# A change to a kernel

A Trainium2 kernel in Tile for eight cores. Each change is traced through the code before it is run; then its result is given, and at the end why.

## The inputs

From the reference program:

~~~python
D_MODEL = 1024
BATCH = 1
SEQ = 1024
DEPTH = 2
HEAD_DIM = 64
A_HEADS = 4
A_QK = 2 * HEAD_DIM
A_V = 2 * HEAD_DIM
A_WIDTH = A_HEADS * A_V
B_HEADS = 8
B_DIM = HEAD_DIM
B_WIDTH = B_HEADS * B_DIM
DILATED_BRANCHES = ((128, 1), (512, 4), (2048, 16))
ATTN_BLOCK = 128
EVEN_IN = 2 * A_HEADS * A_QK + A_WIDTH + 3 * B_WIDTH
C_HEADS = 4
C_DK = D_MODEL // 2 // C_HEADS
C_DV = D_MODEL // C_HEADS
C_GATE_RANK = 16
C_TAU = 16.0
C_CHUNK = 64
ODD_IN = 2 * C_HEADS * C_DK + 2 * C_HEADS * C_DV + C_GATE_RANK
FFN_HIDDEN = -(-8 * D_MODEL // (3 * 256)) * 256
N_EVEN = (DEPTH + 1) // 2
N_ODD = DEPTH // 2
EPS = 1e-6
kernel_name = "hybrid_diffattn_dilated_gla_block"
f32 = jnp.float32
_drawn_inputs = setup_float32
def setup_float32(seed: int = 0) -> dict:
    key = jax.random.key(0)
    ks = jax.random.split(key, 20)
    def w(k, shape, fan_in, gain=1.0):
        return jax.random.normal(k, shape, f32) * (gain * fan_in ** -0.5)
    return {
        "x": jax.random.normal(ks[0], (BATCH, SEQ, D_MODEL), f32),
        "c": jax.random.normal(ks[1], (BATCH, D_MODEL), f32),
        "ada_w": w(ks[2], (DEPTH, D_MODEL, 6 * D_MODEL), D_MODEL, 0.5),
        "ada_b": 0.01 * jax.random.normal(ks[3], (DEPTH, 6 * D_MODEL), f32),
        "norm_g": 1.0 + 0.02 * jax.random.normal(ks[4], (DEPTH, 4, D_MODEL), f32),
        "ev_w_in": w(ks[5], (N_EVEN, D_MODEL, EVEN_IN), D_MODEL),
        "ev_lambda": 0.1 * jax.random.normal(ks[6], (N_EVEN, 4, HEAD_DIM), f32),
        "ev_subln_g": 1.0 + 0.02 * jax.random.normal(ks[7], (N_EVEN, A_V), f32),
        "ev_w_out": w(ks[8], (N_EVEN, A_WIDTH + B_WIDTH, D_MODEL), A_WIDTH + B_WIDTH),
        "od_w_in": w(ks[9], (N_ODD, D_MODEL, ODD_IN), D_MODEL),
        "od_w_g2": w(ks[10], (N_ODD, C_GATE_RANK, C_HEADS * C_DK), C_GATE_RANK),
        "od_b_g2": 0.1 * jax.random.normal(ks[11], (N_ODD, C_HEADS * C_DK), f32),
        "od_head_g": 1.0 + 0.02 * jax.random.normal(ks[12], (N_ODD, C_DV), f32),
        "od_w_out": w(ks[13], (N_ODD, C_HEADS * C_DV, D_MODEL), C_HEADS * C_DV),
        "ffn_w_gate": w(ks[14], (DEPTH, D_MODEL, FFN_HIDDEN), D_MODEL),
        "ffn_w_up": w(ks[15], (DEPTH, D_MODEL, FFN_HIDDEN), D_MODEL),
        "ffn_w_down": w(ks[16], (DEPTH, FFN_HIDDEN, D_MODEL), FFN_HIDDEN),
    }
def setup_float32(seed=0):
    import zlib
    import numpy as np
    out = dict(_drawn_inputs(seed))
    spreads = {}
    factors = {}
    for name, (base, spread) in spreads.items():
        noise = np.random.default_rng([zlib.crc32(name.encode()), seed]).standard_normal(out[name].shape)
        drawn = base * np.exp(spread * noise) if base else spread * noise
        out[name] = __import__('jax').numpy.asarray(drawn.astype(out[name].dtype))
    for name, factor in factors.items():
        out[name] = (out[name] * factor).astype(out[name].dtype)
    return out
def setup_inputs():
    return {k: jnp.asarray(v).astype(jnp.bfloat16) for k, v in setup_float32(0).items()}
~~~

## The kernel

This version passes the check below. Parts that the changes do not touch are left out, as marked.

~~~python
import functools
import math
import numpy as np
from concourse import bass, mybir
from concourse.libnrt import (
    TRN2_NUM_CORES_PER_NODE,
    PhysicalAddress,
    get_dma_mask_from_physical,
    logical_to_physical_core_id,
)
from concourse.kernels.custom_comms.operand import DstId, remote_transfer
NODE = TRN2_NUM_CORES_PER_NODE
BF = mybir.dt.bfloat16
F32 = mybir.dt.float32
ACT = mybir.ActivationFunctionType
ALU = mybir.AluOpType
AX = mybir.AxisListType
GR = [list(range(8))]
EPS = 1e-6
D = 1024
HID = 1408
MT = HID // 128
NEG = -1.0e30
EXP_SET = "natural_log_exp_and_others"
SILU_SET = "silu_and_others"
LAM_INIT = 0.8 - 0.6 * math.exp(0.0)
def input_shard_spec():
    return {
        "ffn_w_gate": (None, None, "hbm"),
        "ffn_w_up": (None, None, "hbm"),
        "ffn_w_down": (None, "hbm", None),
        "od_w_out": (None, "hbm", None),
        "od_w_g2": (None, None, "hbm"),
        "od_b_g2": (None, "hbm"),
    }
@functools.cache
def phys_of(par):
    return [logical_to_physical_core_id(lg, par, trn_type="TRN2") for lg in range(NODE)]
def arms(tc):
    n = NODE if phys_of(0) == phys_of(1) else 4 * NODE
    for arm in tc.SwitchCoreId([mybir.EngineType.Pool], n=n):
        ph = phys_of(arm.node_id_4 & 1)
        lg = arm.logical % NODE
        base = lg - lg % 8
        yield lg % 8, ph[lg], [ph[base + i] for i in range(8)]
# ... lines 46 to 48 left out
    for pd, dst, src in sorted(items, key=lambda it: bin(get_dma_mask_from_physical(ps, it[0])).count("1")):
# ... lines 50 to 58 left out
def exchange(tc, shared, plan_of, total, per):
    with tc.collective(replica_groups=GR, shared_outs=shared, sems=1, alternate_barrier_sems=True) as cc:
        for r, ps, ph in arms(tc):
            items = [(ph[q], dst, src) for q, dst, src in plan_of(r)]
            cc.remote_dma_fused(sends(cc.sems[0].sem, ps, items, per))
        cc.wait_inc(cc.sems[0], total, acquire=shared)
def bcast(tc, dst, src, **kw):
    with tc.collective(replica_groups=GR, shared_outs=[dst], sems=1) as cc:
        inc = cc.remote_dma_broadcast_einops(dst, src, remote_sem=cc.sems[0], **kw)
        cc.wait_inc(cc.sems[0], inc, acquire=[dst])
# ... lines 69 to 74 left out
    core = np.zeros((8, 8), np.float32)
    for r in range(8):
        core[r, 0] = -(2.0 ** (-2.0 * (r // 2 + 1)))
        core[r, 1] = -(2.0 ** (-1.0 * (r + 1)))
        for q in range(3):
            core[r, 2 + q] = 1.0 if q < r // 2 else 0.0
        core[r, 5] = r % 2
        core[r, 6] = 1 - r % 2
# ... lines 83 to 95 left out
def kernel(tc, ins, outs):
    nc = tc.nc
    out = outs[0]
    x_in = ins["x"][0]
    V, S, G, T = nc.vector, nc.scalar, nc.gpsimd, nc.tensor
    mb_np, core_np, u_np, m_np = const_arrays()
    mb_d = nc.inline_tensor(mb_np, name="mb_tab")
    core_d = nc.inline_tensor(core_np, name="core_tab")
    u_d = nc.inline_tensor(u_np, name="u_tab")
    m_d = nc.inline_tensor(m_np, name="m_tab")
    id_d = nc.inline_tensor(np.eye(128, dtype=np.float32), name="id_tab")
    pid = nc.partition_id()
    par = pid % 2
    from contextlib import ExitStack
    with ExitStack() as es:
        pp = es.enter_context(tc.sbuf_pool(name="persist", bufs=1))
        ps = es.enter_context(tc.psum_pool(name="psum", bufs=1))
        def PA(name, dt=F32):
            return ps.tile([128, 1024], F32, name=name, tag="A", bufs=2)
        def PB(name, shape=(128, 512), dt=F32):
            return ps.tile(list(shape), dt, name=name, tag="B", bufs=4)
        def load(dst, src, eng=None):
            return (eng or nc.sync).dma_start(out=dst, in_=src)
        ident_f = pp.tile([128, 128], F32, name="ident_f")
        ident = pp.tile([128, 128], BF, name="ident")
        tri = pp.tile([128, 128], F32, name="tri")
        U4 = pp.tile([128, 512], BF, name="U4")
        core = pp.tile([128, 8], F32, name="core")
        cols = pp.tile([128, 72], F32, name="cols")
        mods = pp.tile([128, 2, 48], F32, name="mods")
        wg0 = pp.tile([128, 8, HID], BF, name="wg", tag="wg")
        wu0 = pp.tile([128, 8, HID], BF, name="wu", tag="wu")
        wd0 = pp.tile([128, MT, D], BF, name="wd", tag="wd")
        x_f = pp.tile([128, D], F32, name="x_f")
        x_b = pp.tile([128, D], BF, name="x_b")
        t_row = pp.tile([128, D], F32, name="t_row")
        A_row = [pp.tile([128, D], BF, name=f"A_row{i}") for i in range(2)]
        junk = pp.tile([128, D], BF, name="junk")
        diag = pp.tile([128, 128], BF, name="diag")
        hT_own = pp.tile([128, 8, 128], BF, name="hT_own")
        one1 = pp.tile([1, 1], BF, name="one1")
        epst = pp.tile([128, 1], F32, name="epst")
        def preload(which):
            tc.keep_in_program_order(S.preload_act_table_set(which))
# ... lines 140 to 142 left out
        def gate(dst, dep):
            V.tensor_copy(dst[0:1], dep[0:1])
        def rstd2(ssq, name):
            b_ = pp.tile([128, 1], F32, name=name + "b", tag="rs_b", bufs=2)
            r = pp.tile([128, 1], F32, name=name, tag="rs_r", bufs=2)
            S.activation(b_[:], ssq[:, 1:2], ACT.Identity, scale=1.0 / D, bias=epst[:, 0:1])
            S.activation(r[:], ssq[:, 0:1], ACT.Ln, scale=1.0 / D, bias=b_[:, 0:1])
            S.activation(r[:], r[:], ACT.Exp, scale=-0.5)
            return r
# ... lines 152 to 164 left out
        def post_norm(yh, arow, name, stats=True):
            ssq = pp.tile([128, 2], F32, name=name + "ssq", tag="ssq2", bufs=2)
            hs = [slice(0, 512), slice(512, 1024)]
            for h in range(2):
                S.activation(junk[:, hs[h]], yh[h][:], ACT.Square, accum_out=ssq[:, h:h + 1])
            for h in (1, 0):
                V.tensor_tensor(t_row[:, hs[h]], yh[h][:], arow[:, hs[h]], ALU.mult)
            r = rstd2(ssq, name + "r")
            ssx = pp.tile([128, 2], F32, name=name + "ssx", tag="ssx", bufs=2)
            for h in range(2):
                V.scalar_tensor_tensor(x_b[:, hs[h]], t_row[:, hs[h]], r[:, 0:1], x_f[:, hs[h]], ALU.mult, ALU.add)
                if stats:
                    S.activation(junk[:, hs[h]], x_b[:, hs[h]], ACT.Square, accum_out=ssx[:, h:h + 1])
            state["r"] = r
            return ssx
        def x_update():
            V.scalar_tensor_tensor(x_f[:], t_row[:], state["r"][:, 0:1], x_f[:], ALU.mult, ALU.add)
        def row_bcast(dst, colv, name):
            cb = pp.tile([128, 8], BF, name=name + "cb", tag="cb", bufs=2)
            V.tensor_copy(cb[:], colv)
            for hf in range(2):
                p = PB(f"{name}{hf}", (128, 4, 128))
                for c in range(4):
                    T.matmul(p[:, c, :], cb[:, hf * 4 + c:hf * 4 + c + 1].to_broadcast([128, 128]), ident[:], start=True, stop=True)
                (V.tensor_copy if hf else S.copy)(dst[:, hf * 512:(hf + 1) * 512], p[:].rearrange("p c t -> p (c t)"))
        def ffn(layer, g, u, d, arow, sp, ssx, last, after=None):
            gcol = sp.tile([128, 8], F32, name=f"gcol{layer}")
            h_par = sp.tile([128, 8, 128], BF, name=f"hpar{layer}")
# ... lines 193 to 201 left out
            for hi, h in enumerate((hT_own, h_par)):
                act = sp.tile([128, MT, 128], BF, name=f"act{layer}{hi}")
                acts.append(act)
                for m0 in range(0, MT, 4):
# ... lines 206 to 213 left out
                    sg = sp.tile([128, 512], F32, name=f"sg{layer}{hi}{m0}", tag="sg", bufs=2)
# ... lines 215 to 217 left out
            dsend = sp.tile([128, D], BF, name=f"dsend{layer}")
            drecv = sp.tile([128, D], BF, name=f"drecv{layer}")
# ... lines 220 to 234 left out
        q1 = p1.enter_context(tc.sbuf_pool(name="ph1", bufs=1))
        cT = q1.tile([128, 8], BF, name="cT")
        load(cT[:], ins["c"][0].rearrange("(p j) -> p j", j=8))
        xb = q1.tile([128, 8, D], BF, name="xb", tag="xb")
        def load_x(t):
            load(xb[:, t:t + 1], x_in[t * 128:(t + 1) * 128].rearrange("(b p) d -> p b d", p=128))
        load_x(0)
        load_x(1)
        ada_a = q1.tile([128, 8, 256], BF, name="ada_a")
        load(ada_a[:], ins["ada_w"][0].rearrange("(p j) n -> p j n", j=8)[:, :, bass.ds(pid * 256, 256)])
        adab = q1.tile([1, 1536], BF, name="adab")
        load(adab[:, 0:256], ins["ada_b"][0:1, bass.ds(pid * 256, 256)])
        load(x_b[:], x_in[bass.ds(pid * 128, 128), :])
        load(ident_f[:], id_d[:, :])
        load_x(2)
        load(core[:], core_d[bass.ds(pid, 1), :].to_broadcast([128, 8]))
        wq = q1.tile([128, 8, 449], BF, name="wq")
        V.memset(wq[:, :, 384:385], 0.0)
        win = ins["ev_w_in"][0].rearrange("(c p) n -> p c n", p=128)
        hd2 = (pid // 2) * 128
        def load_wq(o, base, wd_):
            load(wq[:, :, o:o + wd_], win[:, :, bass.ds(base, wd_)])
        load_wq(0, 0 + pid * 64, 64)
        load_wq(64, 1536 + pid * 64, 64)
        load_wq(128, 512 + pid * 64, 64)
        load_wq(192, 2048 + pid * 64, 64)
        rows = q1.tile([72, 128], F32, name="rows")
        rows_b = q1.tile([72, 128], BF, name="rows_b")
        V.memset(rows_b[:], 0.0)
        TB = q1.tile([128, 1024], F32, name="TB")
        TA = q1.tile([128, 1024], F32, name="TA")
        lamr = q1.tile([128, 4, 64], BF, name="lamr")
        U4f = q1.tile([128, 512], F32, name="U4f", tag="sn", bufs=3)
        lp = q1.tile([128, 2, 64], F32, name="lp")
        ls = q1.tile([128, 2], F32, name="ls")
        nlam = q1.tile([128, 1], F32, name="nlam")
        G.iota(TA[:], pattern=[[-1, 1024]], base=896, channel_multiplier=1, allow_small_or_imprecise_dtypes=True)
        V.tensor_copy(ident[:], ident_f[:])
        ce = q1.tile([128, 8], F32, name="ce")
        cs = q1.tile([128, 8], BF, name="cs")
        S.activation(ce[:], cT[:], ACT.Exp, scale=-1.0)
        V.tensor_scalar(ce[:], ce[:], 1.0, None, ALU.add)
        V.reciprocal(ce[:], ce[:])
        V.tensor_tensor(cs[:], ce[:], cT[:], ALU.mult)
        def mod_cols(pm, i0, a, b0, n):
            for m in range(n):
                for j in range(8):
                    T.matmul(pm[:, i0 + m:i0 + m + 1], a[:, j, m * 128:(m + 1) * 128], cs[:, j:j + 1], start=j == 0, stop=False)
                T.matmul(pm[:, i0 + m:i0 + m + 1], adab[0:1, b0 + m * 128:b0 + (m + 1) * 128], one1[:], start=False, stop=True)
        pm0 = PB("pm0")
        mod_cols(pm0, 0, ada_a, 0, 2)
        mr0 = q1.tile([128, 8, 3], F32, name="mr0")
        ms0 = q1.tile([128, 3], F32, name="ms0")
        S.activation(junk[:], x_b[:], ACT.Square, accum_out=ms0[:, 2:3])
        V.tensor_copy(ms0[:, 0:2], pm0[:, 0:2])
        bcast(tc, mr0[:], ms0[:], repeat="R p f -> S p R f")
        for t in range(3, 8):
            gate(xb[:, t, 0:1], ms0[:, 0:1])
            load_x(t)
        load(rows_b[0:64, :], ins["norm_g"].rearrange("l i (c p) -> (l i c) p", p=128))
        load(rows_b[64:65, :], ins["ev_subln_g"][:, :])
        load(rows_b[65:67, :], ins["od_head_g"][0].rearrange("(c p) -> c p", p=128))
        load_wq(256, 1024 + hd2, 128)
        load_wq(385, 2560 + pid * 64, 64)
        load(TB[:], mb_d[:, :])
        load(lamr[:], ins["ev_lambda"][:, :, :].to_broadcast([128, 4, 64]))
        load(adab[:, 256:768], ins["ada_b"][0:1, bass.ds(2048 + pid * 512, 512)])
        load(adab[:, 768:1536], ins["ada_b"][1:2, bass.ds(pid * 768, 768)])
        load(tri[:], m_d[:, :])
        load(U4f[:], u_d[:, :])
        V.tensor_copy(mods[:, 0, 0:16].rearrange("p (r f) -> p r f", r=8), mr0[:, :, 0:2])
        tbx = q1.tile([128, 1024], F32, name="tbx", tag="sn", bufs=3)
        G.tensor_scalar(tbx[:], TA[:], core[:, 1:2], None, ALU.mult)
        G.tensor_scalar(TA[:], TA[:], core[:, 0:1], None, ALU.mult)
        G.affine_select(out=TA[:], in_=TA[:], pattern=[[-1, 1024]], compare_op=ALU.is_ge, fill=NEG, base=896, channel_multiplier=1)
        G.tensor_tensor(TB[:], TB[:], tbx[:], ALU.add)
        ssq8 = q1.tile([128, 8], F32, name="ssq8")
        lr8 = q1.tile([128, 8], F32, name="lr8")
        r8 = q1.tile([128, 8], F32, name="r8")
        h1T = q1.tile([128, 8, 1024], BF, name="h1T")
        for t in range(8):
            if t < 3:
                jv = q1.tile([128, D], BF, name=f"jv{t}", tag="p", bufs=3)
                if t == 1:
                    S.activation(jv[:], xb[:, t, :], ACT.Square, accum_out=ssq8[:, t:t + 1])
                else:
                    V.tensor_tensor_reduce(jv[:], xb[:, t, :], xb[:, t, :], 1.0, 0.0, ALU.mult, ALU.add, ssq8[:, t:t + 1])
                S.activation(lr8[:, t:t + 1], ssq8[:, t:t + 1], ACT.Ln, scale=1.0 / D, bias=epst[:, 0:1])
                S.activation(r8[:, t:t + 1], lr8[:, t:t + 1], ACT.Exp, scale=-0.5)
            elif t == 3:
                S.activation(lr8[:, 3:8], mr0[:, 3:8, 2], ACT.Ln, scale=1.0 / D, bias=epst[:, 0:1])
                S.activation(r8[:, 3:8], lr8[:, 3:8], ACT.Exp, scale=-0.5)
            dg = q1.tile([128, 128], BF, name=f"dg{t}", tag="dg", bufs=3)
            V.tensor_scalar(dg[:], ident[:], r8[:, t:t + 1], None, ALU.mult)
            for hf in range(2):
                p = PB(f"h1p{t}{hf}", (128, 4, 128))
                for c in range(4):
                    T.matmul(p[:, c, :], xb[:, t, (hf * 4 + c) * 128:(hf * 4 + c + 1) * 128], dg[:], start=True, stop=True)
                if hf:
                    V.tensor_copy(h1T[:, 4:8, t * 128:(t + 1) * 128], p[:])
                else:
                    S.copy(h1T[:, 0:4, t * 128:(t + 1) * 128], p[:])
        V.tensor_copy(rows[:], rows_b[:])
        pr = PB("prows")
        T.transpose(pr[:, 0:72], rows[:], ident_f[0:72, 0:72])
        V.tensor_copy(cols[:], pr[:, 0:72])
        a1 = q1.tile([128, 8], F32, name="a1")
        shb = q1.tile([128, 8], BF, name="shb")
        V.scalar_tensor_tensor(a1[:], mods[:, 0, 8:16], 1.0, cols[:, 0:8], ALU.add, ALU.mult)
        V.tensor_copy(shb[:], mods[:, 0, 0:8])
        qkb = q1.tile([128, 2], F32, name="qkb")
        vb = q1.tile([128, 193], F32, name="vb")
        pb1 = PB("pb1")
        for i in range(2):
            for k in range(8):
                T.matmul(pb1[:, i:i + 1], wq[:, k, i * 128:(i + 1) * 128], shb[:, k:k + 1], start=k == 0, stop=k == 7)
        V.tensor_scalar(qkb[:, 0:1], pb1[:, 0:1], 0.125, None, ALU.mult)
        V.tensor_copy(qkb[:, 1:2], pb1[:, 1:2])
        for k in range(8):
            V.tensor_scalar(wq[:, k, 0:256], wq[:, k, 0:256], a1[:, k:k + 1], None, ALU.mult)
        qT = q1.tile([128, 1024], BF, name="qT")
        kT = q1.tile([128, 1024], BF, name="kT")
        vs = q1.tile([128, 8, 193], BF, name="vs")
        def proj_qk0(n):
            for i, (dst, o, sc) in enumerate(((qT, 0, 0.125), (kT, 128, 1.0))):
                p = PB(f"qk{o}{n}")
                for k in range(8):
                    T.matmul(p[:], wq[:, k, o:o + 128], h1T[:, k, n * 512:(n + 1) * 512], start=k == 0, stop=k == 7)
                S.activation(dst[:, n * 512:(n + 1) * 512], p[:], ACT.Identity, bias=qkb[:, i:i + 1], scale=sc)
        def v_prep():
            pb2 = PB("pb2")
            for k in range(8):
                T.matmul(pb2[:, 0:193], shb[:, k:k + 1].to_broadcast([128, 128]), wq[:, k, 256:449], start=k == 0, stop=k == 7)
            V.tensor_copy(vb[:], pb2[:, 0:193])
            V.memset(vb[:, 128:129], 1.0)
            for k in range(8):
                V.tensor_scalar(wq[:, k, 256:449], wq[:, k, 256:449], a1[:, k:k + 1], None, ALU.mult)
        def proj_v0(t):
            p = PB(f"vp{t}", (128, 2, 193))
            for i in range(2):
                for k in range(8):
                    T.matmul(p[:, i, :], h1T[:, k, (t + i) * 128:(t + i + 1) * 128], wq[:, k, 256:449], start=k == 0, stop=k == 7)
            V.tensor_tensor(vs[:, t:t + 2, :], p[:], vb[:].unsqueeze(1).to_broadcast([128, 2, 193]), ALU.add)
        V.tensor_copy(U4[:], U4f[:])
        wo0 = q1.tile([128, 8, D], BF, name="wo0")
        ada_r = q1.tile([128, 8, 1280], BF, name="ada_r", tag="xb")
        load(ada_r[:, :, 0:512], ins["ada_w"][0].rearrange("(p j) n -> p j n", j=8)[:, :, bass.ds(2048 + pid * 512, 512)])
        load(ada_r[:, :, 512:1280], ins["ada_w"][1].rearrange("(p j) n -> p j n", j=8)[:, :, bass.ds(pid * 768, 768)])
        gate(wo0[:, 0, 0:1], shb[:, 0:1])
        load(wo0[:], ins["ev_w_out"][0].rearrange("(c p) n -> p c n", p=128))
        for a in range(0, 8, 2):
            gate(wg0[:, a, 0:1], shb[:, 0:1])
            load(wg0[:, a:a + 2], ins["ffn_w_gate"][0, a * 128:(a + 2) * 128].rearrange("(c p) n -> p c n", p=128))
        for a in range(0, 8, 2):
            gate(wu0[:, a, 0:1], shb[:, 0:1])
            load(wu0[:, a:a + 2], ins["ffn_w_up"][0, a * 128:(a + 2) * 128].rearrange("(c p) n -> p c n", p=128))
        o_send = q1.tile([128, 8, 192], BF, name="o_send")
        o_recv = q1.tile([128, 8, 192], BF, name="o_recv")
        items = [(qb, hd) for qb in range(7, -1, -1) for hd in range(2)]
        heads = ((0, TA, 0, 128, 128, 0), (64, TB, 128, 64, 0, 128))
        live = {}
        def att_scores(i):
            qb, hd = items[i]
            hb, tab = heads[hd][:2]
            nk = (qb + 1) * 128
            sp_ = PA(f"s{qb}{hb}")
            for n0 in range(0, nk, 512):
                n1 = min(n0 + 512, nk)
                T.matmul(sp_[:, n0:n1], qT[hb:hb + 64, qb * 128:(qb + 1) * 128], kT[hb:hb + 64, n0:n1], start=True, stop=True)
            sn = t_row if i % 5 == 3 else x_f if i % 5 == 4 else q1.tile([128, 1024], F32, name=f"sn{qb}{hb}", tag="sn", bufs=3)
            nm = q1.tile([128, 1], F32, name=f"nm{qb}{hb}", tag="nm", bufs=4)
            V.tensor_tensor_reduce(sn[:, :nk], sp_[:, :nk], tab[:, 896 - qb * 128:1024], -1.0, 3.0e38, ALU.add, ALU.min, nm[:])
            pr_ = junk if i % 4 == 3 else q1.tile([128, 1024], BF, name=f"p{qb}{hb}", tag="p", bufs=3)
            S.activation(pr_[:, :nk], sn[:, :nk], ACT.Exp, bias=nm[:], scale=-1.0)
            live[i] = pr_
        def att_flip(i):
            qb, hd = items[i]
            pr_ = live[i]
            ptp = PB(f"ptp{qb}{hd}", (128, 8, 128), BF)
            for b in range(qb + 1):
                T.transpose(ptp[:, b, :], pr_[:, b * 128:(b + 1) * 128], ident[:])
            pt = q1.tile([128, 8, 128], BF, name=f"pt{qb}{hd}", tag="pt", bufs=3)
            if hd and qb % 2:
                V.tensor_copy(pt[:, :qb + 1, :], ptp[:, :qb + 1, :])
            else:
                S.copy(pt[:, :qb + 1, :], ptp[:, :qb + 1, :])
            live[i] = pt
        def att_out(i):
            qb, hd = items[i]
            pt = live.pop(i)
            _, _, vo, vw, dc, oo = heads[hd]
            po = PB(f"po{qb}{hd}", (128, 130))
            for b in range(qb + 1):
                T.matmul(po[:, 0:vw + 1], pt[:, b, :], vs[:, b, vo:vo + vw + 1], start=b == 0, stop=b == qb)
            rc = q1.tile([128, 1], F32, name=f"rc{qb}{hd}", tag="rc", bufs=4)
            V.reciprocal(rc[:], po[:, dc:dc + 1])
            v0 = 0 if dc else 1
            V.tensor_scalar(o_send[:, qb, oo:oo + vw], po[:, v0:v0 + vw], rc[:, 0:1], None, ALU.mult)
        rowL1 = [pp.tile([128, D], BF, name=f"rowL1{i}") for i in range(2)]
        gtmp = q1.tile([128, 8], F32, name="gtmp")
        sub_c = pp.tile([128, 1], F32, name="sub_c")
        def make_row(l, which, dst):
            V.scalar_tensor_tensor(gtmp[:], mods[:, l, 16 + 24 * which:24 + 24 * which], 1.0,
                                   cols[:, l * 32 + 8 + 16 * which:l * 32 + 16 + 16 * which], ALU.add, ALU.mult)
            row_bcast(dst[:], gtmp[:], f"rb{l}{which}")
        ms1 = q1.tile([128, 10], F32, name="ms1")
        mr1 = q1.tile([128, 8, 10], F32, name="mr1")
        def mods_rest(m):
            pm1 = PB(f"pm1{m}")
            for i in range(m, m + 2):
                for j in range(8):
                    T.matmul(pm1[:, i:i + 1], ada_r[:, j, i * 128:(i + 1) * 128], cs[:, j:j + 1], start=j == 0, stop=False)
                T.matmul(pm1[:, i:i + 1], adab[0:1, 256 + i * 128:256 + (i + 1) * 128], one1[:], start=False, stop=True)
            V.tensor_copy(ms1[:, m:m + 2], pm1[:, m:m + 2])
        N_ = len(items)
        with tc.manual_schedule(engines={mybir.EngineType.PE}):
            proj_qk0(0)
            proj_qk0(1)
            att_scores(0)
            att_scores(1)
            v_prep()
            proj_v0(0)
            proj_v0(2)
            att_scores(2)
            proj_v0(4)
            proj_v0(6)
            att_flip(0)
            for s_ in range(5):
                att_scores(s_ + 3)
                att_flip(s_ + 1)
                att_out(s_)
                mods_rest(2 * s_)
        bcast(tc, mr1[:], ms1[:], repeat="R p f -> S p R f")
        with tc.manual_schedule(engines={mybir.EngineType.PE}):
            for s_ in range(5, N_):
                if s_ + 3 < N_:
                    att_scores(s_ + 3)
                if s_ + 1 < N_:
                    att_flip(s_ + 1)
                att_out(s_)
                if s_ == 12:
# ... lines 476 to 490 left out
        ya = q1.tile([128, 4, 128], BF, name="ya", tag="sn", bufs=3)
        s4 = q1.tile([128, 4], F32, name="s4")
        yb = q1.tile([128, 8, 128], BF, name="yb", tag="p", bufs=3)
        yT = q1.tile([128, 8, 128], BF, name="yT", tag="pt", bufs=3)
# ... lines 495 to 509 left out
        py = [PB(f"py{n}") for n in range(2)]
# ... lines 511 to 524 left out
        od = q2.tile([128, 8, 1552], BF, name="od")
        wo1 = q2.tile([128, 4, D], BF, name="wo1")
        wg1 = q2.tile([128, 8, HID], BF, name="wg1")
        wg2b = q2.tile([17, 256], BF, name="wg2b")
# ... lines 529 to 543 left out
        wu1 = pp.tile([128, 8, HID], BF, name="wu1", tag="wu")
        wd1 = pp.tile([128, MT, D], BF, name="wd1", tag="wd")
        with tc.sbuf_pool(name="gla", bufs=1) as g:
            gcol = g.tile([128, 8], F32, name="gcolo")
            V.scalar_tensor_tensor(gcol[:], mods[:, 1, 8:16], 1.0, cols[:, 32:40], ALU.add, ALU.mult)
            norm_T(ssx, gcol, mods[:, 1, 0:8], lambda c: hT_own[:, c, :], "o1")
            h_par = g.tile([128, 8, 128], BF, name="hpo")
            exchange(tc, [h_par[:]], lambda r: [(r ^ 1, h_par[:], hT_own[:])], 16, 16)
            hs = (hT_own, h_par)
            glT = g.tile([32, 2, 128], BF, name="glT")
# ... lines 554 to 556 left out
            az = g.tile([128, 2, 256], F32, name="az")
            la = g.tile([128, 2, 256], BF, name="la")
            gq = g.tile([128, 2, 2, 128], BF, name="gq")
            gk = g.tile([128, 2, 2, 128], BF, name="gk")
            gv = g.tile([128, 2, 512], BF, name="gv")
            sr = g.tile([128, 2, 512], F32, name="sr")
            pqk = {}
            def gates(s_):
                for k in range(8):
                    T.matmul(pgl[0:16, s_, :], od[:, k, 1536:1552], hs[s_][:, k, :], start=k == 0, stop=k == 7)
                V.tensor_copy(glT[0:16, s_, :], pgl[0:16, s_, :])
                T.matmul(pz[:, s_, :], glT[0:17, s_, :], wg2b[:], start=True, stop=True)
                S.activation(az[:, s_, :], pz[:, s_, :], ACT.Abs)
                S.activation(az[:, s_, :], az[:, s_, :], ACT.Exp, scale=-1.0)
                S.activation(az[:, s_, :], az[:, s_, :], ACT.Ln, bias=1.0)
                V.scalar_tensor_tensor(la[:, s_, :], pz[:, s_, :], 0.0, az[:, s_, :], ALU.min, ALU.subtract)
            def proj_qk(nm_, s_, o, dst, sc):
                p = PB(f"p{nm_}{s_}", (128, 2, 128))
                for h in range(2):
                    for k in range(8):
                        T.matmul(p[:, h, :], od[:, k, o + h * 128:o + (h + 1) * 128], hs[s_][:, k, :], start=k == 0, stop=k == 7)
                V.tensor_scalar(dst[:, :, s_, :], p[:], sc, None, ALU.mult)
            def proj_v(s_):
                p = PB(f"pv{s_}")
                for k in range(8):
                    T.matmul(p[:], hs[s_][:, k, :], od[:, k, 512:1024], start=k == 0, stop=k == 7)
                V.tensor_copy(gv[:, s_, :], p[:])
            def proj_r(s_):
                p = PB(f"prr{s_}")
                for k in range(8):
                    T.matmul(p[:], hs[s_][:, k, :], od[:, k, 1024:1536], start=k == 0, stop=k == 7)
                S.activation(sr[:, s_, :], p[:], ACT.Silu)
# ... lines 589 to 598 left out
            E = g.tile([128, 2, 2, 5, 128], BF, name="E")
            Dk = g.tile([128, 2, 2], F32, name="Dk")
            cD = g.tile([128, 2, 2], F32, name="cD")
            aD = g.tile([128, 2, 2], F32, name="aD")
            D1 = g.tile([128, 2, 2], F32, name="D1")
            kE = g.tile([128, 2, 2, 128], BF, name="kE")
            kn = g.tile([128, 2, 2, 128], BF, name="kn")
            LS = g.tile([128, 514], BF, name="LS")
            LR = g.tile([128, 4, 514], BF, name="LR")
            G.memset(LR[:], 0.0)
            pb = []
            for h in range(2):
                p = ps.tile([128, 2, 4, 128], F32, name=f"pb{h}", tag="A", bufs=2)
# ... lines 612 to 632 left out
            def state_plan(r):
                return [(q, LR[:, r // 2], LS[:]) for q in range(8) if q % 2 == r % 2 and q != r]
# ... lines 635 to 647 left out
            qB = g.tile([128, 2, 2, 128], BF, name="qB")
            qt = g.tile([128, 2, 2, 128], BF, name="qt")
            kt = g.tile([128, 2, 2, 128], BF, name="kt")
            kU = g.tile([128, 2, 2, 128], BF, name="kU")
            ko = g.tile([128, 2, 2, 64], BF, name="ko")
            qo = g.tile([128, 2, 2, 64], BF, name="qo")
# ... lines 654 to 659 left out
            at = g.tile([128, 2, 2, 128], BF, name="at")
            ax = g.tile([128, 2, 2, 128], BF, name="ax")
# ... lines 662 to 682 left out
            am = g.tile([128, 3, 2, 2], F32, name="am")
            fD = g.tile([128, 2, 2], F32, name="fD")
# ... lines 685 to 690 left out
            ss = g.tile([128, 2, 2], F32, name="ss")
            ro = g.tile([128, 2, 2], F32, name="ro")
            go = g.tile([128, 2, 512], BF, name="go")
            gT = g.tile([128, 2, 4, 128], BF, name="gT")
            dsend = g.tile([128, D], BF, name="dsendo")
            drecv = g.tile([128, D], BF, name="drecvo")
            yo = []
            for s_ in (1, 0):
                for q in (2, 1, 0):
                    for h in range(2):
                        qc = g.tile([128, 128], BF, name=f"qc{s_}{q}{h}", tag="qc", bufs=6)
# ... lines 702 to 728 left out
        with tc.sbuf_pool(name="f1", bufs=1) as sp1:
            every = sp1.tile([128, 7, D], BF, name="every")
# ... lines 731 to 744 left out
~~~

## The check

Each version is built for the chip and then run in the instruction-level simulator with its race detector on. The run must end, and the outputs must be finite and agree with the reference within bounds. A version can fail by a data race, a semaphore race, a deadlock, NaN or inf, wrong values, a read of memory that it has not written, or a refusal by the build. The simulator fills memory that was never written with NaN and refuses most reads of bytes that still belong to an earlier tile. Tile gives a tile its slot at its first write; tiles of one tag take their slots in the order in which the code first writes them, while other ready work may be reordered; a deadlock over slots is found when the kernel is built.

## Change 1, to the kernel above

~~~diff
--- before.py
+++ after.py
@@ -233,134 +233,94 @@
             return post_norm(pd, arow, f"pf{layer}", not last)
         p1 = es.enter_context(ExitStack())
         q1 = p1.enter_context(tc.sbuf_pool(name="ph1", bufs=1))
+        order3 = {mybir.EngineType.PE, mybir.EngineType.DVE, mybir.EngineType.Activation, mybir.EngineType.SP}
         cT = q1.tile([128, 8], BF, name="cT")
-        load(cT[:], ins["c"][0].rearrange("(p j) -> p j", j=8))
         xb = q1.tile([128, 8, D], BF, name="xb", tag="xb")
-        def load_x(t):
-            load(xb[:, t:t + 1], x_in[t * 128:(t + 1) * 128].rearrange("(b p) d -> p b d", p=128))
-        load_x(0)
-        load_x(1)
-        ada_a = q1.tile([128, 8, 256], BF, name="ada_a")
-        load(ada_a[:], ins["ada_w"][0].rearrange("(p j) n -> p j n", j=8)[:, :, bass.ds(pid * 256, 256)])
-        adab = q1.tile([1, 1536], BF, name="adab")
-        load(adab[:, 0:256], ins["ada_b"][0:1, bass.ds(pid * 256, 256)])
-        load(x_b[:], x_in[bass.ds(pid * 128, 128), :])
-        load(ident_f[:], id_d[:, :])
-        load_x(2)
-        load(core[:], core_d[bass.ds(pid, 1), :].to_broadcast([128, 8]))
-        wq = q1.tile([128, 8, 449], BF, name="wq")
-        V.memset(wq[:, :, 384:385], 0.0)
-        win = ins["ev_w_in"][0].rearrange("(c p) n -> p c n", p=128)
-        hd2 = (pid // 2) * 128
-        def load_wq(o, base, wd_):
-            load(wq[:, :, o:o + wd_], win[:, :, bass.ds(base, wd_)])
-        load_wq(0, 0 + pid * 64, 64)
-        load_wq(64, 1536 + pid * 64, 64)
-        load_wq(128, 512 + pid * 64, 64)
-        load_wq(192, 2048 + pid * 64, 64)
         rows = q1.tile([72, 128], F32, name="rows")
         rows_b = q1.tile([72, 128], BF, name="rows_b")
-        V.memset(rows_b[:], 0.0)
+        ada_a = q1.tile([128, 8, 256], BF, name="ada_a")
+        adab = q1.tile([1, 1536], BF, name="adab")
+        wq = q1.tile([128, 8, 449], BF, name="wq")
         TB = q1.tile([128, 1024], F32, name="TB")
         TA = q1.tile([128, 1024], F32, name="TA")
         lamr = q1.tile([128, 4, 64], BF, name="lamr")
         U4f = q1.tile([128, 512], F32, name="U4f", tag="sn", bufs=3)
+        tbx = q1.tile([128, 1024], F32, name="tbx", tag="sn", bufs=3)
         lp = q1.tile([128, 2, 64], F32, name="lp")
         ls = q1.tile([128, 2], F32, name="ls")
         nlam = q1.tile([128, 1], F32, name="nlam")
-        G.iota(TA[:], pattern=[[-1, 1024]], base=896, channel_multiplier=1, allow_small_or_imprecise_dtypes=True)
-        V.tensor_copy(ident[:], ident_f[:])
         ce = q1.tile([128, 8], F32, name="ce")
         cs = q1.tile([128, 8], BF, name="cs")
-        S.activation(ce[:], cT[:], ACT.Exp, scale=-1.0)
-        V.tensor_scalar(ce[:], ce[:], 1.0, None, ALU.add)
-        V.reciprocal(ce[:], ce[:])
-        V.tensor_tensor(cs[:], ce[:], cT[:], ALU.mult)
-        def mod_cols(pm, i0, a, b0, n):
-            for m in range(n):
-                for j in range(8):
-                    T.matmul(pm[:, i0 + m:i0 + m + 1], a[:, j, m * 128:(m + 1) * 128], cs[:, j:j + 1], start=j == 0, stop=False)
-                T.matmul(pm[:, i0 + m:i0 + m + 1], adab[0:1, b0 + m * 128:b0 + (m + 1) * 128], one1[:], start=False, stop=True)
-        pm0 = PB("pm0")
-        mod_cols(pm0, 0, ada_a, 0, 2)
         mr0 = q1.tile([128, 8, 3], F32, name="mr0")
         ms0 = q1.tile([128, 3], F32, name="ms0")
-        S.activation(junk[:], x_b[:], ACT.Square, accum_out=ms0[:, 2:3])
-        V.tensor_copy(ms0[:, 0:2], pm0[:, 0:2])
-        bcast(tc, mr0[:], ms0[:], repeat="R p f -> S p R f")
-        for t in range(3, 8):
-            gate(xb[:, t, 0:1], ms0[:, 0:1])
-            load_x(t)
-        load(rows_b[0:64, :], ins["norm_g"].rearrange("l i (c p) -> (l i c) p", p=128))
-        load(rows_b[64:65, :], ins["ev_subln_g"][:, :])
-        load(rows_b[65:67, :], ins["od_head_g"][0].rearrange("(c p) -> c p", p=128))
-        load_wq(256, 1024 + hd2, 128)
-        load_wq(385, 2560 + pid * 64, 64)
-        load(TB[:], mb_d[:, :])
-        load(lamr[:], ins["ev_lambda"][:, :, :].to_broadcast([128, 4, 64]))
-        load(adab[:, 256:768], ins["ada_b"][0:1, bass.ds(2048 + pid * 512, 512)])
-        load(adab[:, 768:1536], ins["ada_b"][1:2, bass.ds(pid * 768, 768)])
-        load(tri[:], m_d[:, :])
-        load(U4f[:], u_d[:, :])
-        V.tensor_copy(mods[:, 0, 0:16].rearrange("p (r f) -> p r f", r=8), mr0[:, :, 0:2])
-        tbx = q1.tile([128, 1024], F32, name="tbx", tag="sn", bufs=3)
-        G.tensor_scalar(tbx[:], TA[:], core[:, 1:2], None, ALU.mult)
-        G.tensor_scalar(TA[:], TA[:], core[:, 0:1], None, ALU.mult)
-        G.affine_select(out=TA[:], in_=TA[:], pattern=[[-1, 1024]], compare_op=ALU.is_ge, fill=NEG, base=896, channel_multiplier=1)
-        G.tensor_tensor(TB[:], TB[:], tbx[:], ALU.add)
+        ms1 = q1.tile([128, 10], F32, name="ms1")
+        mr1 = q1.tile([128, 8, 10], F32, name="mr1")
+        a1 = q1.tile([128, 8], F32, name="a1")
+        shb = q1.tile([128, 8], BF, name="shb")
         ssq8 = q1.tile([128, 8], F32, name="ssq8")
         lr8 = q1.tile([128, 8], F32, name="lr8")
         r8 = q1.tile([128, 8], F32, name="r8")
         h1T = q1.tile([128, 8, 1024], BF, name="h1T")
-        for t in range(8):
-            if t < 3:
-                jv = q1.tile([128, D], BF, name=f"jv{t}", tag="p", bufs=3)
-                if t == 1:
-                    S.activation(jv[:], xb[:, t, :], ACT.Square, accum_out=ssq8[:, t:t + 1])
-                else:
-                    V.tensor_tensor_reduce(jv[:], xb[:, t, :], xb[:, t, :], 1.0, 0.0, ALU.mult, ALU.add, ssq8[:, t:t + 1])
-                S.activation(lr8[:, t:t + 1], ssq8[:, t:t + 1], ACT.Ln, scale=1.0 / D, bias=epst[:, 0:1])
-                S.activation(r8[:, t:t + 1], lr8[:, t:t + 1], ACT.Exp, scale=-0.5)
-            elif t == 3:
-                S.activation(lr8[:, 3:8], mr0[:, 3:8, 2], ACT.Ln, scale=1.0 / D, bias=epst[:, 0:1])
-                S.activation(r8[:, 3:8], lr8[:, 3:8], ACT.Exp, scale=-0.5)
-            dg = q1.tile([128, 128], BF, name=f"dg{t}", tag="dg", bufs=3)
-            V.tensor_scalar(dg[:], ident[:], r8[:, t:t + 1], None, ALU.mult)
+        qkb = q1.tile([128, 2], F32, name="qkb")
+        vb = q1.tile([128, 193], F32, name="vb")
+        qT = q1.tile([128, 1024], BF, name="qT")
+        kT = q1.tile([128, 1024], BF, name="kT")
+        vs = q1.tile([128, 8, 193], BF, name="vs")
+        wo0 = q1.tile([128, 8, D], BF, name="wo0")
+        o_send = q1.tile([128, 8, 192], BF, name="o_send")
+        o_recv = q1.tile([128, 8, 192], BF, name="o_recv")
+        gtmp = q1.tile([128, 8], F32, name="gtmp")
+        rowL1 = [pp.tile([128, D], BF, name=f"rowL1{i}") for i in range(2)]
+        sub_c = pp.tile([128, 1], F32, name="sub_c")
+        win = ins["ev_w_in"][0].rearrange("(c p) n -> p c n", p=128)
+        hd2 = (pid // 2) * 128
+        heads = ((0, TA, 0, 128), (64, TB, 128, 64))
+        items = [(qb, hd) for qb in range(7, -1, -1) for hd in range(2)]
+        N_ = len(items)
+        live = {}
+        def load_x(t):
+            load(xb[:, t:t + 1], x_in[t * 128:(t + 1) * 128].rearrange("(b p) d -> p b d", p=128))
+        def load_wq(o, base, wd_):
+            load(wq[:, :, o:o + wd_], win[:, :, bass.ds(base, wd_)])
+        def mod_cols(pm, i0, a, a0, b0, n):
+            for m in range(n):
+                for j in range(8):
+                    T.matmul(pm[:, i0 + m:i0 + m + 1], a[:, j, a0 + m * 128:a0 + (m + 1) * 128], cs[:, j:j + 1], start=j == 0, stop=False)
+                T.matmul(pm[:, i0 + m:i0 + m + 1], adab[0:1, b0 + m * 128:b0 + (m + 1) * 128], one1[:], start=False, stop=True)
+        def square_sum(t, eng):
+            jv = q1.tile([128, D], BF, name=f"jv{t}", tag="p", bufs=3)
+            if eng == "S":
+                S.activation(jv[:], xb[:, t, :], ACT.Square, accum_out=ssq8[:, t:t + 1])
+            else:
+                V.tensor_tensor_reduce(jv[:], xb[:, t, :], xb[:, t, :], 1.0, 0.0, ALU.mult, ALU.add, ssq8[:, t:t + 1])
+        def rstd8(a, b, src):
+            S.activation(lr8[:, a:b], src, ACT.Ln, scale=1.0 / D, bias=epst[:, 0:1])
+            S.activation(r8[:, a:b], lr8[:, a:b], ACT.Exp, scale=-0.5)
+        dgs = {}
+        def make_dg(t):
+            dgs[t] = q1.tile([128, 128], BF, name=f"dg{t}", tag="dg", bufs=3)
+            V.tensor_scalar(dgs[t][:], ident[:], r8[:, t:t + 1], None, ALU.mult)
+        def flip_x(t):
             for hf in range(2):
                 p = PB(f"h1p{t}{hf}", (128, 4, 128))
                 for c in range(4):
-                    T.matmul(p[:, c, :], xb[:, t, (hf * 4 + c) * 128:(hf * 4 + c + 1) * 128], dg[:], start=True, stop=True)
-                if hf:
-                    V.tensor_copy(h1T[:, 4:8, t * 128:(t + 1) * 128], p[:])
-                else:
-                    S.copy(h1T[:, 0:4, t * 128:(t + 1) * 128], p[:])
-        V.tensor_copy(rows[:], rows_b[:])
-        pr = PB("prows")
-        T.transpose(pr[:, 0:72], rows[:], ident_f[0:72, 0:72])
-        V.tensor_copy(cols[:], pr[:, 0:72])
-        a1 = q1.tile([128, 8], F32, name="a1")
-        shb = q1.tile([128, 8], BF, name="shb")
-        V.scalar_tensor_tensor(a1[:], mods[:, 0, 8:16], 1.0, cols[:, 0:8], ALU.add, ALU.mult)
-        V.tensor_copy(shb[:], mods[:, 0, 0:8])
-        qkb = q1.tile([128, 2], F32, name="qkb")
-        vb = q1.tile([128, 193], F32, name="vb")
-        pb1 = PB("pb1")
-        for i in range(2):
-            for k in range(8):
-                T.matmul(pb1[:, i:i + 1], wq[:, k, i * 128:(i + 1) * 128], shb[:, k:k + 1], start=k == 0, stop=k == 7)
-        V.tensor_scalar(qkb[:, 0:1], pb1[:, 0:1], 0.125, None, ALU.mult)
-        V.tensor_copy(qkb[:, 1:2], pb1[:, 1:2])
-        for k in range(8):
-            V.tensor_scalar(wq[:, k, 0:256], wq[:, k, 0:256], a1[:, k:k + 1], None, ALU.mult)
-        qT = q1.tile([128, 1024], BF, name="qT")
-        kT = q1.tile([128, 1024], BF, name="kT")
-        vs = q1.tile([128, 8, 193], BF, name="vs")
+                    T.matmul(p[:, c, :], xb[:, t, (hf * 4 + c) * 128:(hf * 4 + c + 1) * 128], dgs[t][:], start=True, stop=True)
+                (V.tensor_copy if hf else S.copy)(h1T[:, hf * 4:hf * 4 + 4, t * 128:(t + 1) * 128], p[:])
         def proj_qk0(n):
             for i, (dst, o, sc) in enumerate(((qT, 0, 0.125), (kT, 128, 1.0))):
                 p = PB(f"qk{o}{n}")
                 for k in range(8):
                     T.matmul(p[:], wq[:, k, o:o + 128], h1T[:, k, n * 512:(n + 1) * 512], start=k == 0, stop=k == 7)
                 S.activation(dst[:, n * 512:(n + 1) * 512], p[:], ACT.Identity, bias=qkb[:, i:i + 1], scale=sc)
+        def qk_prep():
+            pb1 = PB("pb1")
+            for i in range(2):
+                for k in range(8):
+                    T.matmul(pb1[:, i:i + 1], wq[:, k, i * 128:(i + 1) * 128], shb[:, k:k + 1], start=k == 0, stop=k == 7)
+            V.tensor_scalar(qkb[:, 0:1], pb1[:, 0:1], 0.125, None, ALU.mult)
+            V.tensor_copy(qkb[:, 1:2], pb1[:, 1:2])
+            for k in range(8):
+                V.tensor_scalar(wq[:, k, 0:256], wq[:, k, 0:256], a1[:, k:k + 1], None, ALU.mult)
         def v_prep():
             pb2 = PB("pb2")
             for k in range(8):
@@ -375,24 +335,6 @@
                 for k in range(8):
                     T.matmul(p[:, i, :], h1T[:, k, (t + i) * 128:(t + i + 1) * 128], wq[:, k, 256:449], start=k == 0, stop=k == 7)
             V.tensor_tensor(vs[:, t:t + 2, :], p[:], vb[:].unsqueeze(1).to_broadcast([128, 2, 193]), ALU.add)
-        V.tensor_copy(U4[:], U4f[:])
-        wo0 = q1.tile([128, 8, D], BF, name="wo0")
-        ada_r = q1.tile([128, 8, 1280], BF, name="ada_r", tag="xb")
-        load(ada_r[:, :, 0:512], ins["ada_w"][0].rearrange("(p j) n -> p j n", j=8)[:, :, bass.ds(2048 + pid * 512, 512)])
-        load(ada_r[:, :, 512:1280], ins["ada_w"][1].rearrange("(p j) n -> p j n", j=8)[:, :, bass.ds(pid * 768, 768)])
-        gate(wo0[:, 0, 0:1], shb[:, 0:1])
-        load(wo0[:], ins["ev_w_out"][0].rearrange("(c p) n -> p c n", p=128))
-        for a in range(0, 8, 2):
-            gate(wg0[:, a, 0:1], shb[:, 0:1])
-            load(wg0[:, a:a + 2], ins["ffn_w_gate"][0, a * 128:(a + 2) * 128].rearrange("(c p) n -> p c n", p=128))
-        for a in range(0, 8, 2):
-            gate(wu0[:, a, 0:1], shb[:, 0:1])
-            load(wu0[:, a:a + 2], ins["ffn_w_up"][0, a * 128:(a + 2) * 128].rearrange("(c p) n -> p c n", p=128))
-        o_send = q1.tile([128, 8, 192], BF, name="o_send")
-        o_recv = q1.tile([128, 8, 192], BF, name="o_recv")
-        items = [(qb, hd) for qb in range(7, -1, -1) for hd in range(2)]
-        heads = ((0, TA, 0, 128, 128, 0), (64, TB, 128, 64, 0, 128))
-        live = {}
         def att_scores(i):
             qb, hd = items[i]
             hb, tab = heads[hd][:2]
@@ -404,7 +346,12 @@
             sn = t_row if i % 5 == 3 else x_f if i % 5 == 4 else q1.tile([128, 1024], F32, name=f"sn{qb}{hb}", tag="sn", bufs=3)
             nm = q1.tile([128, 1], F32, name=f"nm{qb}{hb}", tag="nm", bufs=4)
             V.tensor_tensor_reduce(sn[:, :nk], sp_[:, :nk], tab[:, 896 - qb * 128:1024], -1.0, 3.0e38, ALU.add, ALU.min, nm[:])
-            pr_ = junk if i % 4 == 3 else q1.tile([128, 1024], BF, name=f"p{qb}{hb}", tag="p", bufs=3)
+            live[i] = (sn, nm)
+        def att_exp(i):
+            qb, hd = items[i]
+            nk = (qb + 1) * 128
+            sn, nm = live[i]
+            pr_ = junk if i % 4 == 3 else q1.tile([128, 1024], BF, name=f"p{qb}{hd}", tag="p", bufs=3)
             S.activation(pr_[:, :nk], sn[:, :nk], ACT.Exp, bias=nm[:], scale=-1.0)
             live[i] = pr_
         def att_flip(i):
@@ -422,57 +369,142 @@
         def att_out(i):
             qb, hd = items[i]
             pt = live.pop(i)
-            _, _, vo, vw, dc, oo = heads[hd]
-            po = PB(f"po{qb}{hd}", (128, 130))
+            _, _, vo, vw = heads[hd]
+            if hd == 0:
+                live["po"] = PB(f"po{qb}", (128, 194))
+            po = live["po"]
             for b in range(qb + 1):
-                T.matmul(po[:, 0:vw + 1], pt[:, b, :], vs[:, b, vo:vo + vw + 1], start=b == 0, stop=b == qb)
-            rc = q1.tile([128, 1], F32, name=f"rc{qb}{hd}", tag="rc", bufs=4)
-            V.reciprocal(rc[:], po[:, dc:dc + 1])
-            v0 = 0 if dc else 1
-            V.tensor_scalar(o_send[:, qb, oo:oo + vw], po[:, v0:v0 + vw], rc[:, 0:1], None, ALU.mult)
-        rowL1 = [pp.tile([128, D], BF, name=f"rowL1{i}") for i in range(2)]
-        gtmp = q1.tile([128, 8], F32, name="gtmp")
-        sub_c = pp.tile([128, 1], F32, name="sub_c")
+                T.matmul(po[:, 129 * hd:129 * hd + vw + 1], pt[:, b, :], vs[:, b, vo:vo + vw + 1], start=b == 0, stop=b == qb)
+            if hd:
+                rc = q1.tile([128, 2], F32, name=f"rc{qb}", tag="rc", bufs=4)
+                V.reciprocal(rc[:], po[:, 128:130])
+                V.tensor_scalar(o_send[:, qb, 0:128], po[:, 0:128], rc[:, 0:1], None, ALU.mult)
+                V.tensor_scalar(o_send[:, qb, 128:192], po[:, 130:194], rc[:, 1:2], None, ALU.mult)
+        def mods_rest(m):
+            pm1 = PB(f"pm1{m}")
+            mod_cols(pm1, 0, ada_r, m * 128, 256 + m * 128, 2)
+            V.tensor_copy(ms1[:, m:m + 2], pm1[:, 0:2])
+        def att_step(s_):
+            if s_ + 3 < N_:
+                att_scores(s_ + 3)
+            if s_ + 1 < N_:
+                att_flip(s_ + 1)
+            att_out(s_)
+            if s_ + 3 < N_:
+                att_exp(s_ + 3)
         def make_row(l, which, dst):
             V.scalar_tensor_tensor(gtmp[:], mods[:, l, 16 + 24 * which:24 + 24 * which], 1.0,
                                    cols[:, l * 32 + 8 + 16 * which:l * 32 + 16 + 16 * which], ALU.add, ALU.mult)
             row_bcast(dst[:], gtmp[:], f"rb{l}{which}")
-        ms1 = q1.tile([128, 10], F32, name="ms1")
-        mr1 = q1.tile([128, 8, 10], F32, name="mr1")
-        def mods_rest(m):
-            pm1 = PB(f"pm1{m}")
-            for i in range(m, m + 2):
-                for j in range(8):
-                    T.matmul(pm1[:, i:i + 1], ada_r[:, j, i * 128:(i + 1) * 128], cs[:, j:j + 1], start=j == 0, stop=False)
-                T.matmul(pm1[:, i:i + 1], adab[0:1, 256 + i * 128:256 + (i + 1) * 128], one1[:], start=False, stop=True)
-            V.tensor_copy(ms1[:, m:m + 2], pm1[:, m:m + 2])
-        N_ = len(items)
-        with tc.manual_schedule(engines={mybir.EngineType.PE}):
+        G.iota(TA[:], pattern=[[-1, 1024]], base=896, channel_multiplier=1, allow_small_or_imprecise_dtypes=True)
+        with tc.manual_schedule(engines=order3):
+            V.memset(rows_b[:], 0.0)
+            V.memset(wq[:, :, 384:385], 0.0)
+            load(cT[:], ins["c"][0].rearrange("(p j) -> p j", j=8))
+            load(ident_f[:], id_d[:, :])
+            load_x(0)
+            load(rows_b[0:64, :], ins["norm_g"].rearrange("l i (c p) -> (l i c) p", p=128))
+            load(rows_b[64:65, :], ins["ev_subln_g"][:, :])
+            load(rows_b[65:67, :], ins["od_head_g"][0].rearrange("(c p) -> c p", p=128))
+            load(ada_a[:], ins["ada_w"][0].rearrange("(p j) n -> p j n", j=8)[:, :, bass.ds(pid * 256, 256)])
+            load(adab[:, 0:256], ins["ada_b"][0:1, bass.ds(pid * 256, 256)])
+            load(x_b[:], x_in[bass.ds(pid * 128, 128), :])
+            load_x(1)
+            load_x(2)
+            load(core[:], core_d[bass.ds(pid, 1), :].to_broadcast([128, 8]))
+            load_wq(0, 0 + pid * 64, 64)
+            load_wq(64, 1536 + pid * 64, 64)
+            S.activation(ce[:], cT[:], ACT.Exp, scale=-1.0)
+            V.tensor_scalar(ce[:], ce[:], 1.0, None, ALU.add)
+            V.reciprocal(ce[:], ce[:])
+            V.tensor_tensor(cs[:], ce[:], cT[:], ALU.mult)
+            V.tensor_copy(ident[:], ident_f[:])
+            square_sum(0, "V")
+            rstd8(0, 1, ssq8[:, 0:1])
+            make_dg(0)
+            V.tensor_copy(rows[:], rows_b[:])
+            pr = PB("prows")
+            T.transpose(pr[:, 0:72], rows[:], ident_f[0:72, 0:72])
+            V.tensor_copy(cols[:], pr[:, 0:72])
+            flip_x(0)
+            pm0 = PB("pm0")
+            mod_cols(pm0, 0, ada_a, 0, 0, 2)
+            V.tensor_copy(ms0[:, 0:2], pm0[:, 0:2])
+            S.activation(junk[:], x_b[:], ACT.Square, accum_out=ms0[:, 2:3])
+        bcast(tc, mr0[:], ms0[:], repeat="R p f -> S p R f")
+        G.tensor_scalar(tbx[:], TA[:], core[:, 1:2], None, ALU.mult)
+        G.tensor_scalar(TA[:], TA[:], core[:, 0:1], None, ALU.mult)
+        G.affine_select(out=TA[:], in_=TA[:], pattern=[[-1, 1024]], compare_op=ALU.is_ge, fill=NEG, base=896, channel_multiplier=1)
+        G.tensor_tensor(TB[:], TB[:], tbx[:], ALU.add)
+        with tc.manual_schedule(engines=order3):
+            for t in range(3, 8):
+                gate(xb[:, t, 0:1], ms0[:, 0:1])
+            load_wq(128, 512 + pid * 64, 64)
+            load_wq(192, 2048 + pid * 64, 64)
+            for t in range(3, 8):
+                load_x(t)
+            load_wq(256, 1024 + hd2, 128)
+            load_wq(385, 2560 + pid * 64, 64)
+            load(TB[:], mb_d[:, :])
+            load(lamr[:], ins["ev_lambda"][:, :, :].to_broadcast([128, 4, 64]))
+            load(adab[:, 256:768], ins["ada_b"][0:1, bass.ds(2048 + pid * 512, 512)])
+            load(adab[:, 768:1536], ins["ada_b"][1:2, bass.ds(pid * 768, 768)])
+            load(tri[:], m_d[:, :])
+            load(U4f[:], u_d[:, :])
+            square_sum(1, "S")
+            square_sum(2, "V")
+            rstd8(1, 2, ssq8[:, 1:2])
+            rstd8(2, 3, ssq8[:, 2:3])
+            make_dg(1)
+            make_dg(2)
+            flip_x(1)
+            flip_x(2)
+            rstd8(3, 8, mr0[:, 3:8, 2])
+            V.tensor_copy(mods[:, 0, 0:16].rearrange("p (r f) -> p r f", r=8), mr0[:, :, 0:2])
+            V.scalar_tensor_tensor(a1[:], mods[:, 0, 8:16], 1.0, cols[:, 0:8], ALU.add, ALU.mult)
+            V.tensor_copy(shb[:], mods[:, 0, 0:8])
+            make_dg(3)
+            make_dg(4)
+            qk_prep()
+            flip_x(3)
+            flip_x(4)
+            make_dg(5)
+            make_dg(6)
             proj_qk0(0)
+            flip_x(5)
+            make_dg(7)
+            flip_x(6)
+            flip_x(7)
+            ada_r = q1.tile([128, 8, 1280], BF, name="ada_r", tag="xb")
+            load(ada_r[:, :, 0:512], ins["ada_w"][0].rearrange("(p j) n -> p j n", j=8)[:, :, bass.ds(2048 + pid * 512, 512)])
+            load(ada_r[:, :, 512:1280], ins["ada_w"][1].rearrange("(p j) n -> p j n", j=8)[:, :, bass.ds(pid * 768, 768)])
+            load(wo0[:], ins["ev_w_out"][0].rearrange("(c p) n -> p c n", p=128))
+            for a in range(0, 8, 2):
+                load(wg0[:, a:a + 2], ins["ffn_w_gate"][0, a * 128:(a + 2) * 128].rearrange("(c p) n -> p c n", p=128))
+            for a in range(0, 8, 2):
+                load(wu0[:, a:a + 2], ins["ffn_w_up"][0, a * 128:(a + 2) * 128].rearrange("(c p) n -> p c n", p=128))
             proj_qk0(1)
             att_scores(0)
+            v_prep()
             att_scores(1)
-            v_prep()
             proj_v0(0)
             proj_v0(2)
+            att_exp(0)
+            att_exp(1)
             att_scores(2)
             proj_v0(4)
             proj_v0(6)
+            att_exp(2)
+            V.tensor_copy(U4[:], U4f[:])
             att_flip(0)
             for s_ in range(5):
-                att_scores(s_ + 3)
-                att_flip(s_ + 1)
-                att_out(s_)
+                att_step(s_)
                 mods_rest(2 * s_)
         bcast(tc, mr1[:], ms1[:], repeat="R p f -> S p R f")
-        with tc.manual_schedule(engines={mybir.EngineType.PE}):
+        with tc.manual_schedule(engines=order3):
             for s_ in range(5, N_):
-                if s_ + 3 < N_:
-                    att_scores(s_ + 3)
-                if s_ + 1 < N_:
-                    att_flip(s_ + 1)
-                att_out(s_)
-                if s_ == 12:
+                att_step(s_)
+                if s_ == 10:
                     V.tensor_tensor(lp[:], lamr[:, 0::2, :], lamr[:, 1::2, :], ALU.mult)
                     V.reduce_sum(ls[:], lp[:], AX.X)
                     S.activation(ls[:], ls[:], ACT.Exp)
~~~

### Trace

1. The hunks, in order.
 - The head of phase 1 gains `order3` (PE, DVE, Activation, SP). All tile declarations move up, and loads and computations become helper functions. The tag `sn` (3 slots) now holds `U4f`, `tbx` and the score tiles.
 - `mod_cols` gains a column offset `a0`. `square_sum`, `rstd8`, `make_dg`, `flip_x` and `qk_prep` replace the loop over `t` (tags `p`, `dg`, `B`).
 - The loads of `ada_r`, `wo0`, `wg0`, `wu0` move, and the gates on `shb` go. `U4` is copied later.
 - `att_scores` is split: `att_exp` takes the Exp and the `p` tile.
 - `att_out` puts both heads in one `po` of 194 columns, with one reciprocal of [128, 2].
 - `mods_rest` calls `mod_cols`; `att_step` is new.
 - The body is issued anew: iota, ordered block one, `bcast`, four GpSimd instructions, ordered block two, the second `bcast`, ordered block three; the `s_ == 12` work moves to 10.

2. Block one, first reads. `V.memset(rows_b[:], 0.0)` comes before the three loads into rows 0 to 66, and rows 67 to 71 keep zero. `V.tensor_copy(rows[:], rows_b[:])` follows. `cT`, `ident_f` and `xb` tile 0 are loaded before `ce`, `ident` and `square_sum(0, "V")` use them. `make_dg(0)` reads `r8[:, 0:1]`, written by `rstd8(0, 1, ...)`. `pm0` gets two columns from `ada_a` with a0 = 0, as before. `ms0` has columns 0 and 1 from `pm0` and column 2 from the Square, so all three are written before `bcast` sends them.

3. The four GpSimd instructions after `bcast`. Each operand needs a writer earlier in the code.
 - `G.tensor_scalar(tbx[:], TA[:], core[:, 1:2], ...)`: `TA` has the iota and `core` was loaded in block one.
 - The next two rework `TA` in place.
 - `G.tensor_tensor(TB[:], TB[:], tbx[:], ALU.add)` reads all 128 x 1024 fp32 of `TB`. Who wrote `TB`? Its declaration writes nothing. Block one loads `cT`, `ident_f`, `xb`, `rows_b`, `ada_a`, `adab`, `x_b`, `core` and `wq`, not `TB`. The only load, `load(TB[:], mb_d[:, :])`, now stands in block two, after this addition. In the old code that load stood before the addition.

4. Can scheduling turn this round? Dependencies follow program order: the addition writes `TB`, so the later DMA is a write after both a read and a write of the same tile and must wait for it. The load sits inside `manual_schedule` on SP, later in the code. There is therefore no order in which the add sees the table. The slot is taken by the addition itself, being the first write, so its input bytes were never written and the simulator holds NaN there. The read is certain on every one of the eight cores.

5. What follows that read? The sum is NaN throughout `TB`, then the DMA overwrites it with the plain `mb_tab`. `att_scores` for hd = 1 reads `tab[:, 896 - qb * 128:1024]` from `TB` without the per-head slope `core[:, 1:2]` times distance. Were the read let through, the B-heads would be finite but biased wrongly. The unwritten read comes before that.

6. Does a deadlock over slots come earlier, at build? Tag `sn`: `tbx` and `U4f` take two slots and score 0 the third. Score 1 can take the slot of `tbx`, whose last reader is the addition of step 3, on GpSimd, with nothing behind it. Score 2 needs another slot. `V.tensor_copy(U4[:], U4f[:])` stands after `att_scores(2)` on DVE, so `U4f` cannot serve. `att_exp(0)` and `att_exp(1)` do stand before `att_scores(2)`, so the slot of score 0 comes free from Activation. Slots come from a free pool, so score 2 need not take the one of `U4f`. Scores 3 and 4 use `t_row` and `x_f`; score 5 is issued in `att_step(2)`, after the exponentials 0 to 4.

7. Tag `p`: `jv0`, `jv1`, `jv2`, then exponentials 0, 1, 2; index 3 takes `junk`. Exponential 4 is issued in `att_step(1)` after `att_flip(2)`, by when tiles 0 to 2 have their transposes ahead on PE. Tag `dg`: `make_dg(3)` needs `flip_x(0)`, `make_dg(4)` needs `flip_x(1)`, `make_dg(5)` needs `flip_x(2)`, `make_dg(6)` needs `flip_x(3)`, `make_dg(7)` needs `flip_x(4)`; each stands earlier in the code. `ada_r` takes the slot of `xb` after `flip_x(7)`, the last reader. No cycle appears.

8. Tag `B`, four slots: in `att_step(0)` there are `ptp` for item 1 and `po7`, then `pm10`; `po7` lives on into `att_step(1)`, with `ptp` for item 2 and `pm12`. At most one `po` is held across steps, and the others drain by copies that wait on no later bank.

9. The merged `po`. Head 0 fills columns 0 to 128, head 1 columns 129 to 193. The second group's `start=True` clears the written bits of the whole bank, which the Trainium skill's PSUM page says hurts only a group still open; head 0's is finished, and its data stay. Columns 128 and 129 hold the two sums of ones, `vs` column 128 serving both heads, so `po[:, 128:130]` is right, as are values 0:128 and 130:194. 194 fp32 is 776 bytes, within one bank. `mods_rest` with m = 8 reads `ada_r` columns 1024 to 1279 and `adab` 1280 to 1535, in bounds.

10. The removed gates on `shb` only delayed loads of weights; `wo0`, `wg0` and `wu0` are written whole by their DMAs before any use printed here. The work moved to s_ = 10 is partly unprinted; its visible lines read `lamr`, loaded in block two.

11. Weighing. The merged bank, tags and offsets hold. One fault is certain: the GpSimd addition takes `TB` as input before anything has written it. The forecast is a stop or report on that read of unwritten memory, with NaN on the way as the nearest other label, and wrong bias in the B-heads behind both.

Verdict before the run: it reads memory that it has not written, or goes out of bounds (chance of passing: 2 in 100).

### Result

The version read memory that it had not written, or went out of bounds.

~~~text
concourse.bass_interp.WorkerFailure: Worker process crashed during simulation: 1 (exit code 1), 4 (exit code 1), 7 (exit code 1)
Worker 1 raised RuntimeError: Attempt to read data for sbuf tensor TB_140 (id: 33) accessed memory that's uninitialized
(The other workers' errors are in this exception's `raised`, and on stderr.)
~~~

## Trying a fix

Step 3 found it: the `TB_140` of worker 1's RuntimeError is `TB`, read by `G.tensor_tensor(TB[:], TB[:], tbx[:], ALU.add)` before `load(TB[:], mb_d[:, :])`. A repair must restore that order. Moving the addition just behind the load leaves the new SP order whole.

~~~diff
--- before.py
+++ after.py
@@ -436,5 +436,4 @@
         G.tensor_scalar(TA[:], TA[:], core[:, 0:1], None, ALU.mult)
         G.affine_select(out=TA[:], in_=TA[:], pattern=[[-1, 1024]], compare_op=ALU.is_ge, fill=NEG, base=896, channel_multiplier=1)
-        G.tensor_tensor(TB[:], TB[:], tbx[:], ALU.add)
         with tc.manual_schedule(engines=order3):
             for t in range(3, 8):
@@ -447,4 +446,5 @@
             load_wq(385, 2560 + pid * 64, 64)
             load(TB[:], mb_d[:, :])
+            G.tensor_tensor(TB[:], TB[:], tbx[:], ALU.add)
             load(lamr[:], ins["ev_lambda"][:, :, :].to_broadcast([128, 4, 64]))
             load(adab[:, 256:768], ins["ada_b"][0:1, bass.ds(2048 + pid * 512, 512)])
~~~

The addition now reads the loaded table and its slope term, and every score of head 1 comes later. GpSimd is outside `order3`, so no engine's written order changes. The new risk is tag `sn`: `tbx` stays live until the table arrives, and score 1 needs a slot; that load waits on no score. What remains is a fault that the early stop hid, such as the late release of `U4f` or the work at `s_ == 10`, partly left out. Chance of passing: 80 in 100.

The patched version passed the check.

The run confirms that the moved addition finds `TB` loaded and that neither the tag `sn` nor the work at `s_ == 10` fails; the patched version was not run on a chip. The patch cures the fault and keeps the order of all loads. It gives up the freedom to add before the table arrives, which was the fault itself. The load could instead move into block one, after the load of `core`.

## Why change 1 failed

The rule, from the code: a tile's writer must precede its reader in the code, since Tile orders accesses by their place there. In the kernel before the change the addition stood after the load, which is what protected it.

A chip would be harmed, by the code: the load, coming last, overwrites the sum, so head-B scores use the plain table without the slope term. That outcome is not run.

The trace in hindsight. The forecast was right. Step 3 decided it by listing what the first block loads, and step 4 closed the escape through scheduling. Step 1 is inexact: `ada_r` and the tiles made inside the helpers are still declared later, `qk_prep` replaces lines that stood after the loop over `t`, and `sn` held the same tiles before the change; the verdict does not rest on this. Recounted: 67 loaded rows of `rows_b`; the slots of `sn`, `p` and `dg`; 194 columns or 776 bytes in `po`; `ada_r` columns 1024 to 1279 for m = 8. The failing run got past the build, where a deadlock over slots is found, and so bears out steps 6 to 8 on that point; it stopped too early to settle step 9. The patched version keeps the order of issue and the merged `po`, with the addition moved, and passes in the simulator, which bears out step 9 there. The lost slope term of step 5 would be the same fault's second effect; the patched version adds the term after the load. Step 10 rested partly on left-out lines.

To carry over. When a rewrite gathers loads into ordered blocks, check each instruction left outside, above all one that updates a tile in place: the load of its input must still come earlier in the code, since dependencies follow code order.
